# A change to a kernel

A Trainium2 kernel in raw Bass. Each change is traced through the code before it is run; then its result is given, and at the end why.

## The inputs

From the reference program:

~~~python
D_MODEL = 2048
BATCH = 1
SEQ = 256
DEPTH = 1
GRID_W = 64
CTX_LEN = 256
N_MIXERS = 3
N_LAYERS_A = (DEPTH + 2) // N_MIXERS
N_LAYERS_B = (DEPTH + 1) // N_MIXERS
N_LAYERS_C = DEPTH // N_MIXERS
NORM_EPS = 1e-6
ROPE_THETA = 10000.0
SSM_D_INNER = 2 * D_MODEL
SSM_HEAD_DIM = 64
SSM_HEADS = SSM_D_INNER // SSM_HEAD_DIM
SSM_STATE = 128
SSM_GROUPS = 8
SSM_CONV = 3
SSM_CHUNK = 128
SSM_CONV_DIM = SSM_D_INNER + 2 * SSM_GROUPS * SSM_STATE
SSM_IN_DIM = SSM_D_INNER + SSM_CONV_DIM + 2 * SSM_HEADS
HEAD_DIM = 128
WIN_HEADS = D_MODEL // HEAD_DIM
WIN_KV_HEADS = 4
WINDOW = 128
BLOCK = 128
DIFF_HEADS = D_MODEL // (2 * HEAD_DIM)
MOE_GROUPS = 4
MOE_EXPERTS_PER_GROUP = 8
MOE_EXPERTS = MOE_GROUPS * MOE_EXPERTS_PER_GROUP
MOE_TOP_K = 2
MOE_D_FF = D_MODEL // 4
MOE_BLOCK = 128
F32 = jnp.float32
kernel_name = "hybrid_ssd_swa_diffattn_hmoe_dit"
~~~

The reference program's inputs, by name, type and shape:

~~~text
x: float32 [1, 256, 2048]
c: float32 [1, 2048]
ctx: float32 [1, 256, 2048]
c_ctx: float32 [2048]
ada_w: float32 [1, 2048, 12288]
ada_b: float32 [1, 12288]
norm_g: float32 [1, 2, 2048]
ssm_w_in: float32 [1, 2048, 10368]
ssm_conv_w: float32 [1, 3, 6144]
ssm_conv_b: float32 [1, 6144]
ssm_a_log: float32 [1, 2, 64]
ssm_dt_bias: float32 [1, 2, 64]
ssm_d: float32 [1, 64]
ssm_norm_g: float32 [1, 4096]
ssm_w_out: float32 [1, 4096, 2048]
win_w_qkv: float32 [0, 2048, 3072]
win_q_g: float32 [0, 128]
win_k_g: float32 [0, 128]
win_sinks: float32 [0, 16]
win_w_out: float32 [0, 2048, 2048]
diff_w_qkv: float32 [0, 2048, 6144]
diff_q_g: float32 [0, 128]
diff_k_g: float32 [0, 128]
diff_lam: float32 [0, 4, 128]
diff_subln_g: float32 [0, 256]
diff_w_out: float32 [0, 2048, 2048]
moe_w_group: float32 [1, 2048, 4]
moe_b_group: float32 [1, 4]
moe_w_expert: float32 [1, 2048, 32]
moe_b_expert: float32 [1, 32]
moe_w_gate: float32 [1, 32, 2048, 512]
moe_w_up: float32 [1, 32, 2048, 512]
moe_w_down: float32 [1, 32, 512, 2048]
~~~

## The kernel

This version passes the check below. Parts that the changes do not touch are left out, as marked.

~~~python
from contextlib import ExitStack
import numpy as np
import concourse.bass as bass
from concourse import mybir
F32 = mybir.dt.float32
F32R = mybir.dt.float32r
I32 = mybir.dt.int32
U32 = mybir.dt.uint32
ALU = mybir.AluOpType
ACT = mybir.ActivationFunctionType
AX_X = mybir.AxisListType.X
P = 128
EPS = 1e-6
NEG = -1.0e30
CHUNKS = [("B", 0), ("C", 0), ("x", 0), ("z", 0), ("z", 1), ("x", 1), ("z", 2), ("z", 3), ("x", 2), ("x", 3)]
# ... lines 16 to 20 left out
NADA = 8
ADA_STEP = {0: 0, 1: 1, 2: 2, 3: 3, 5: 4, 6: 5, 7: 6, 8: 7}
LOADS = [("w", 0)] + [t for n in range(NCH - 1) for t in [("w", n + 1)] + ([("a", ADA_STEP[n])] if n in ADA_STEP else [])]
RAW = 3
SLOTS = 64
def build(nc, t):
    D = t["x"].shape[2]
    L = t["x"].shape[1]
    LC = t["ctx"].shape[1]
    T = L + LC
    KC = D // P
    TT = L // P
    DI = t["ssm_norm_g"].shape[1]
    IC = DI // P
    HEADS = t["ssm_d"].shape[1]
    CD = t["ssm_conv_w"].shape[2]
    GN = (CD - DI) // 2
    GROUPS = GN // P
    R = HEADS // GROUPS
    GC = IC // GROUPS
# ... lines 41 to 45 left out
    ADA1 = 2 * KC
    ADA2 = 4 * KC
# ... lines 48 to 52 left out
    DT_POS = 4 * NB1 // 2
# ... lines 54 to 57 left out
    HALF = R // 2
# ... lines 59 to 61 left out
    WC = 3 * P
# ... lines 63 to 71 left out
    def w_in_at(g, n):
        kind, c = CHUNKS[n]
        return {"z": Z0 + 512 * g + P * c, "x": X0 + 512 * g + P * c, "B": B0 + P * g, "C": C0 + P * g}[kind]
    def conv_col(g, n):
        kind, c = CHUNKS[n]
        return {"x": GC * g + c, "B": IC + g, "C": IC + GROUPS + g}[kind]
    with ExitStack() as ctx:
        def sb(name, shape, dt=F32):
            return ctx.enter_context(nc.sbuf_tensor(name, shape, dt))
        def sem(name):
            return ctx.enter_context(nc.semaphore(name))
        ident = sb("ident", [P, P])
        ones = sb("ones", [P, P])
# ... lines 85 to 88 left out
        packs = sb("packs", [P, 3, P])
        adab = packs[:, 0, 0:96]
        g0col, g1col = packs[:, 1, 96:112], packs[:, 1, 112:128]
        ngcol = packs[:, 2, 96:128]
        tapc = sb("tapc", [P, 4, 48])
        cvec = sb("cvec", [P, KC, 2])
# ... lines 95 to 97 left out
        sel = sb("sel", [P, 2])
        arow = sb("arow", [P, 512])
# ... lines 100 to 113 left out
        def at(name, kb, shape, dt=F32):
            size = int(np.prod(shape[1:])) * 4
            assert kb * KB + size <= ARENA, name
            return nc.alloc_sbuf_tensor_at(name, shape, dt, offset=base + int(kb * KB))
        hTh = at("hTh", 0, [P, KC, T], F32R)
        hTl = at("hTl", 32, [P, KC, T], F32R)
        raw = at("raw", 64, [P, RAW, D])
        whi = at("whi", 88, [P, 2, D], F32R)
        wlo = at("wlo", 104, [P, 2, D], F32R)
        xtok = at("xtok", 120, [P, 4, 512])
        xdtf = at("xdtf", 128, [P, TT, 512])
        xwf = at("xwf", 132, [P, TT, 512])
        bc = at("bc", 136, [P, R, L])
        ce = at("ce", 144, [P, R, L])
        wts = at("wts", 152, [P, R, WC])
        zs = at("zs", 164, [P, GC, L])
        dx = at("dx", 168, [P, GC, L])
        st = at("st", 172, [P, 2, 512])
# ... lines 132 to 136 left out
        th = at("th", 184, [P, 2, T])
        slx = at("slx", 188, [P, 2, T])
        cbm = at("cbm", 192, [P, 2, WC])
        ybuf = at("ybuf", 195, [P, 2, L])
        xrows = at("xrows", 120, [P, 4, D])
        xnT = at("xnT", 152, [P, KC, T])
        prow = at("prow", 184, [P, 3, P])
        sqr0 = at("sqr0", 186, [P, D])
        dtw = at("dtw", 120, [P, 8, T])
        a1rows = at("a1rows", 186, [P, 2, 512])
        cpad = at("cpad", 194, [P, KC, 32])
        drow = at("drow", 196, [P, HEADS])
        yraw = at("yraw", 0, [P, IC, L])
        yh = at("yh", 32, [P, IC, L], F32R)
# ... lines 151 to 157 stand in the diff
        shift_b = at("shift_b", 180, [P, D])
        x1 = at("x1", 0, [P, TT, D])
        h2 = at("h2", 16, [P, TT, D])
# ... lines 161 to 177 left out
        wt = [at(f"wt{j}", kb, [P, D]) for j, kb in enumerate((88, 96, 104, 112, 152, 160, 168, 176, 120, 128, 136, 144))]
# ... lines 179 to 184 left out
        slot = at("slot", 193.5, [P, P])
        itab = at("itab", 188, [1, 3 * P], I32)
        hdn = at("hdn", 190, [P, FC, SLOTS])
        blkdiag = at("blkdiag", 191, [P, 2, P])
        gtanh = at("gtanh", 191, [P, FC, SLOTS])
        gsil = at("gsil", 192, [P, FC, SLOTS])
# ... lines 191 to 199 stand in the diff
        s_const = sem("s_const")
        s_raw = [sem(f"s_raw{i}") for i in range(RAW)]
        s_ptr = sem("s_ptr")
# ... lines 203 to 210 left out
        s_ada = [sem(f"s_adaq{i}") for i in range(4)]
        s_bT = sem("s_bT")
        s_h = sem("s_h")
        s_hh = sem("s_hh")
        s_hl = sem("s_hl")
# ... lines 216 to 221 stand in the diff
        s_th = sem("s_th")
        s_prod = sem("s_prod")
        s_T = sem("s_T")
# ... lines 225 to 243 left out
        s_ebc = sem("s_ebc")
        s_wts = sem("s_wts")
        s_ce = sem("s_ce")
# ... lines 247 to 265 stand in the diff
        s_yt = sem("s_yt")
        s_yh = sem("s_yh")
        s_yl = sem("s_yl")
        s_a2 = sem("s_a2")
# ... lines 270 to 318 left out
        def a_view(slot):
            return raw[:, slot, :].rearrange("p (k n) -> p k n", k=4)
        def w_view(ring, slot):
            return ring[:, slot, :].rearrange("p (k n) -> p k n", k=KC)
        def raw_of(pos):
            return pos % RAW
        def raw_count(idx3, pos):
            return 16 * (idx3 + pos // RAW + 1)
        POS = {x: i for i, x in enumerate(LOADS)}
        def group_raw(g):
            return PRE // RAW + (len(LOADS) // RAW) * g
        @block.sync
        def _(sp):
            def front_load(pos):
                if pos == DT_POS:
                    src = w_in[:, :, DT0:DT0 + P]
                    sp.dma_start(w_view(raw, pos % RAW), src).then_inc(s_raw[pos % RAW], 16)
                    return
                a = pos - (pos > DT_POS)
                sp.dma_start(a_view(pos % RAW), ada_tile(A1_ORDER[a // 4], a % 4)).then_inc(s_raw[pos % RAW], 16)
            def front_free(pos):
                if pos == DT_POS:
                    sp.wait_ge(s_lo, 1)
                    return
                for i in range(4):
                    sp.wait_ge(s_ada[i], pos - (pos > DT_POS) + 1)
            for pos in range(PRE):
                if pos == RAW:
                    sp.dma_start(xrows[:, 0:2, :], t["x"][0].rearrange("(t p) d -> p t d", p=P)).then_inc(s_x, 16)
                    sp.dma_start(xrows[:, 2:4, :], t["ctx"][0].rearrange("(t p) d -> p t d", p=P)).then_inc(s_x, 16)
                if pos >= RAW:
                    front_free(pos - RAW)
                front_load(pos)
            def slot_free(g, pos, first):
                if pos >= RAW:
                    (kind, n), bg = LOADS[pos - RAW], g
                elif not first:
                    (kind, n), bg = LOADS[pos - RAW + len(LOADS)], g - 1
                else:
                    front_free(PRE - RAW + pos)
                    return
# ... lines 360 to 366 stand in the diff
                    if kind == "w" and CHUNKS[n] == ("z", 0):
                        src = w_in[:, :, bass.ds(g * 256 + g * 256, P)]
                    elif kind == "w":
                        src = w_in[:, :, bass.ds(w_in_at(g, n), P)]
                    else:
                        src = ada_tile(2 * g + (NB1 + n // 4), n % 4)
                    sp.dma_start(a_view(raw_of(pos)) if kind == "a" else w_view(raw, raw_of(pos)), src).then_inc(s_raw[raw_of(pos)], 16)
            group_loads(0, first=True)
            with sp.Fori(1, GROUPS) as g:
                group_loads(g)
            def y_load(g):
                for i in range(2):
# ... lines 379 to 386 stand in the diff
            for k in range(IC):
                if k < RAW:
                    bk, bn = LOADS[len(LOADS) - RAW + k]
# ... lines 390 to 396 stand in the diff
                if k == 2:
                    y_load(GROUPS - 1)
                    sp.wait_ge(s_fin2, IC)
# ... lines 400 to 403 left out
            sp.wait_ge(s_yl, IC)
            sp.wait_ge(s_yss, IC)
# ... lines 406 to 413 left out
            sp.wait_ge(s_wo, IC)
# ... lines 415 to 439 left out
            for q in range(4 * TT):
                nb, tt = q % 4, q // 4
                sp.wait_ge(s_acc2, nblk * (4 * TT) + (4 + q + 1))
                sp.dma_start(t["out"][0, tt * P:(tt + 1) * P, nb * 512:nb * 512 + 512], x1[:, tt, nb * 512:nb * 512 + 512]).then_inc(s_out[q % 2], 16)
# ... lines 444 to 446 left out
        def _(pool):
            pool.memset(ident[:, :], 0.0).then_inc(s_const, 1)
            pool.memset(ones[:, :], 1.0).then_inc(s_const, 1)
# ... lines 450 to 460 left out
            for i in range(2):
                rows = slice(HEADS * i, HEADS * (i + 1))
                pool.dma_start(cum_d[rows, :], dtw[rows, 6, 0:L]).then_inc(s_yst[i], 16)
# ... lines 464 to 470 left out
            def group_io(s):
# ... lines 472 to 474 left out
                for c in range(GC):
                    pool.wait_ge(s_fin2, GC * s + c + 1)
                    pool.dma_start(y_d[bass.ds(512 * s + P * c, P), :], ybuf[:, c % 2, :]).then_inc(s_yst[c % 2], 16)
# ... lines 478 to 487 left out
            pool.wait_ge(s_fin2, IC)
            for i, dst in enumerate((gate_b, shift_b, scale_b)):
                pool.dma_start(dst[:, :], mod_d[KC * i:KC * i + KC, :].rearrange("a b -> (a b)").partition_broadcast(P)).then_inc(s_modb, 16)
            for k in range(IC):
                if k % GC == 0:
                    pool.wait_ge(s_yld[k // GC], 16)
# ... lines 494 to 500 left out
            pool.wait_ge(s_wo, IC)
# ... lines 502 to 509 left out
        def _(act):
            ab = t["ada_b"][0].rearrange("(a b) -> a b", b=P)
            cw = t["ssm_conv_w"][0].rearrange("s (a b) -> (s a) b", b=P)
            col = lambda v: v.rearrange("(a b) -> a b", b=P)
            act.dma_start(prow[96:112, 0, :], col(t["c"][0])).then_inc(s_pack, 16)
            act.dma_start(prow[112:128, 0, :], col(t["c_ctx"])).then_inc(s_pack, 16)
            act.dma_start(prow[0:96, 0, :], ab).then_inc(s_pack, 16)
            act.dma_start(prow[0:96, 1, :], cw[0:96, :]).then_inc(s_pack, 16)
            act.dma_start(prow[96:112, 1, :], col(t["norm_g"][0, 0])).then_inc(s_pack, 16)
            act.dma_start(prow[112:128, 1, :], col(t["norm_g"][0, 1])).then_inc(s_pack, 16)
            act.dma_start(prow[0:48, 2, :], cw[96:144, :]).then_inc(s_pack, 16)
            act.dma_start(prow[48:96, 2, :], col(t["ssm_conv_b"][0])).then_inc(s_pack, 16)
            act.dma_start(prow[96:128, 2, :], col(t["ssm_norm_g"][0])).then_inc(s_pack, 16)
# ... lines 523 to 526 left out
            act.activation(cth[:, :, :], cvec[:, :, :], ACT.Tanh).then_inc(s_cvec, 1)
# ... lines 528 to 536 left out
            for tt in range(4):
                act.activation(xrows[:, tt, :], xrows[:, tt, :], ACT.Copy, scale=rstd[:, tt:tt + 1]).then_inc(s_xn, 1)
            def round_rows(j):
                for k in range(4 * j, 4 * j + 4):
                    act.wait_ge(s_h, 2 * k + 2)
                    act.activation(hTh[:, k, :], xnT[:, k, :], ACT.Copy).then_inc(s_hh, 1)
            def conv_hi(g, n):
                m = NCH * g + (n + 1)
# ... lines 545 to 551 stand in the diff
            act.activation(whi[:, 0, :], raw[:, DT_POS % RAW, :], ACT.Copy).then_inc(s_hi, 1)
            for j in range(1, len(BLOCK_PAIRS)):
                round_rows(j)
            conv_hi(0, 0)
# ... lines 556 to 565 left out
            act.activation(dtw[:, 7, 0:LC], dtw[:, 6, L:T], ACT.Exp, scale=-1.0, bias=tot[:, 0:1]).then_inc(s_dw, 1)
            def tanh_of(g, n):
                w = T if CHUNKS[n][0] in "Bx" else L
                act.wait_ge(s_drain, NCH * g + (n + 1))
                act.activation(th[:, n % 2, 0:w], cv[:, n % 2, 0:w], ACT.Tanh).then_inc(s_th, 1)
            def turn_store(g, n):
                i = TURN_AT[n]
                act.wait_ge(s_T, NTURN * g + (i + 1))
                if n == 0:
                    act.activation(btok[:, :, :], TURN[:, 0:2 * P].rearrange("p (t n) -> p t n", t=2), ACT.Copy).then_inc(s_Tev, 1)
                else:
                    c = CHUNKS[n][1]
                    act.activation(xtok[:, :, P * c:P * c + P], TURN[:, :].rearrange("p (t n) -> p t n", t=4), ACT.Copy).then_inc(s_Tev, 1)
            def decays(s, hf):
                i = 2 * s + (hf + 1)
                act.wait_ge(s_seg, i)
# ... lines 582 to 588 stand in the diff
                for n in range(NCH):
                    if w and n in (4, 9):
                        ada_row(g, n // 9)
                    if w and n + 1 < NCH and not (isinstance(g, int) and g == 0 and n == 0):
                        conv_hi(g, n + 1)
                    if w and n + 1 == NCH:
                        if not (isinstance(g, int) and g == GROUPS - 1):
# ... lines 596 to 602 left out
                    if w and n in CONV_AT:
                        width = T if CHUNKS[n][0] in "Bx" else L
                        act.wait_ge(s_win, NCH * g + (n + 2))
# ... lines 606 to 609 left out
                        col = conv_col(g, n)
                        act.activation(cv[:, n % 2, 0:width], banks[(n + 1) % 2][:, 0:width], ACT.Identity,
                                       scale=tapc[:, 1, bass.ds(col, 1)], bias=tapc[:, 3, bass.ds(col, 1)]).then_inc(s_cvA, 1)
# ... lines 613 to 616 left out
                    if ssd and n == 2:
                        act.wait_ge(s_st, s + 1)
                        act.activation(st[:, 0, :], STK[0][:, :], ACT.Copy)
                        act.activation(st[:, 1, :], STK[1][:, :], ACT.Copy).then_inc(s_stev, 1)
# ... lines 621 to 630 stand in the diff
            steps(GROUPS - 1, True, True)
            steps(GROUPS, False, True)
            for k in range(IC):
                if k % GC == 0:
                    act.wait_ge(s_yld[k // GC], 16)
                act.activation(yh[:, k, :], yraw[:, k, :], ACT.Copy, scale=ngcol[:, k:k + 1]).then_inc(s_yh, 1)
                m = M_OUT + k
                act.wait_ge(s_raw[(OUT0 + k) % RAW], 16 * ((OUT0 + k) // RAW + 1))
                if k >= 2:
                    act.wait_ge(s_wo, k - 1)
                act.activation(whi[:, m % 2, :], raw[:, (OUT0 + k) % RAW, :], ACT.Copy).then_inc(s_hi, 1)
# ... lines 642 to 649 left out
            for k in range(1, KC, 2):
                act.wait_ge(s_h2t, k + 1)
                act.activation(h2T[:, k, :], banks[k % 2][:, 0:L], ACT.Copy).then_inc(s_h2tA, 1)
            for tt in range(TT):
                act.activation(h2h[:, tt, :], h2[:, tt, :], ACT.Copy).then_inc(s_h2h, 1)
# ... lines 655 to 661 left out
            for k in range(1, KC, 2):
                act.wait_ge(s_xg, k + 1)
                act.activation(xgT[:, k, 0:ROWS], banks[4 + k % 4][:, :], ACT.Copy).then_inc(s_xgA, 1)
            act.wait_ge(s_tab, 1)
            nblk = act.value_load(itab[0:1, 2 * P:2 * P + 1], min_val=2, max_val=P)
            def expert(b):
                for h in range(2):
                    act.wait_ge(s_gu[h], b * NQ + NQ)
                act.activation(gsb[:, :], banks[0][:, :], ACT.Copy).then_inc(s_gc, 1)
# ... lines 671 to 677 left out
        def _(dve):
            chained = [0]
            def ch(ins):
                chained[0] += 1
                ins.then_inc(s_v, 1)
                dve.wait_ge(s_v, chained[0])
# ... lines 684 to 692 left out
            dve.tensor_copy(cpad[:, :, 0:2], cvec[:, :, :]).then_inc(s_cvec, 1)
            dve.tensor_reduce(sel[:, :], ident[:, :].rearrange("p (i s) -> p s i", s=32)[:, 0:2, :], AX_X, ALU.add).then_inc(s_cvec, 1)
# ... lines 695 to 701 left out
            def ada_rows(n):
                blk = A1_ORDER[n]
                for i in range(4):
                    dve.wait_ge(s_ada[i], 4 * n + 4)
# ... lines 706 to 724 left out
            def rest(k):
                dve.wait_ge(s_hh, k + 1)
                dve.tensor_tensor(hTl[:, k, :], xnT[:, k, :], hTh[:, k, :].bitcast(F32), ALU.subtract).then_inc(s_hl, 1)
# ... lines 728 to 733 left out
            def lo(m, slot, raw_tile, free=True):
                dve.wait_ge(s_hi, m + 1)
                if free:
                    dve.wait_ge(s_win, m - 1)
                dve.tensor_tensor(wlo[:, slot, :], raw_tile, whi[:, slot, :].bitcast(F32), ALU.subtract).then_inc(s_lo, 1)
            def conv_lo(g, n):
                lo(NCH * g + (n + 1), (n + 1) % 2, raw[:, raw_of(POS[("w", n)]), :],
                   free=not (isinstance(g, int) and g == 0 and n == 0))
            ada_rows(2)
            ada_rows(3)
            lo(0, 0, raw[:, DT_POS % RAW, :], free=False)
            modulated(1)
            for j in range(2, len(BLOCK_PAIRS)):
# ... lines 747 to 752 stand in the diff
            dve.wait_ge(s_win, 1)
            dve.wait_ge(s_pack, 16 * SMALL)
            dve.tensor_scalar(dtw[:, X, :], banks[0][:, :], dtb[:, 0:1], None, ALU.add).then_inc(s_dtx, 1)
# ... lines 756 to 776 left out
            dve.tensor_tensor(dtw[:, WX, 0:LC], dtw[:, WX, 0:LC], dtw[:, SP_, L:T], ALU.mult).then_inc(s_dec, 1)
# ... lines 778 to 781 left out
            def store(g, n):
                kind, c = CHUNKS[n]
# ... lines 784 to 790 left out
                else:
                    i = NTURN * g + TURN_BEFORE[n]
                    if not (isinstance(g, int) and (g == 0 and TURN_BEFORE[n] <= 0)):
                        dve.wait_ge(s_T, i)
                    dst, w = slx[:, n % 2, :], T
                dve.scalar_tensor_tensor(dst, th[:, n % 2, 0:w], 1.0, cv[:, n % 2, 0:w], ALU.add, ALU.mult).then_inc(s_prod, 1)
                if kind == "B":
                    if not (isinstance(g, int) and g == 0):
# ... lines 799 to 801 left out
            def skip_term(g, n):
                c = CHUNKS[n][1]
                dve.wait_ge(s_prod, NCH * g + (n + 1))
                dve.tensor_scalar(dx[:, c, :], slx[:, n % 2, 0:L], dcol[:, bass.ds(GC * g + c, 1)], None, ALU.mult).then_inc(s_dx, 1)
            def differences(s, hf):
# ... lines 807 to 813 stand in the diff
                        j0, j1 = (tokg[:, 2 + j, d, HALF * hf + r:HALF * hf + r + 1] for j in range(2))
                        if d == 0:
                            a, b = (0, 2 * P, 0, L), (2 * P, WC, P, L)
                        else:
                            a, b = (0, P, 0, P), (P, WC, 0, L)
                        for (o0, o1, i0, i1), cj in ((a, j0), (b, j1)):
                            last = dve.tensor_scalar(wts[:, q, o0:o1], bc[:, q, i0:i1], cj, 0.0, ALU.subtract, ALU.min)
                last.then_inc(s_seg, 1)
            def weights(s, hf):
# ... lines 823 to 825 left out
                for d in range(2):
                    w = wts[:, d * HALF:(d + 1) * HALF, :]
# ... lines 828 to 831 left out
                dve.tensor_tensor(ce[:, :, :], ce[:, :, :], cT2[:, :].unsqueeze(1).broadcast_to([P, R, L]), ALU.mult).then_inc(s_ce, 1)
            def scaled_x(s):
# ... lines 834 to 837 left out
                def heads(v):
                    return v.rearrange("p t (r e) -> p t r e", r=R)
                lat, con = heads(xtok[:, 0:2, :]), heads(xtok[:, 2:4, :])
                dve.tensor_tensor(heads(xdtf[:, :, :]), lat, by(0, 0), ALU.mult)
                dve.tensor_tensor(heads(xwf[:, :, :]), con, by(4, 0), ALU.mult)
# ... lines 843 to 849 stand in the diff
                dve.wait_ge(s_fin1, GC * s + (c + 1))
                dve.tensor_tensor(ybuf[:, c % 2, :], ybuf[:, c % 2, :], zs[:, c, :], ALU.mult).then_inc(s_fin2, 1)
            def masked(g):
# ... lines 853 to 856 left out
                dve.tensor_tensor(cbm[:, 0, 2 * P:WC], c1[:, P:L], tri_up[:, :], ALU.mult)
                dve.tensor_tensor(cbm[:, 1, 0:P], c0[:, 0:P], tri_lo[:, :], ALU.mult)
                dve.tensor_copy(cbm[:, 1, P:2 * P], c1[:, 0:P])
                dve.tensor_tensor(cbm[:, 1, 2 * P:WC], c1[:, P:L], tri_lo[:, :], ALU.mult).then_inc(s_cbm, 1)
            def drain(g, n):
                kind = CHUNKS[n][0]
                slot, bank = n % 2, banks[(n + 1) % 2]
                if kind == "z":
                    dve.wait_ge(s_win, NCH * g + (n + 2))
                    dve.tensor_scalar(cv[:, slot, 0:L], bank[:, 0:L], 0.5, None, ALU.mult).then_inc(s_drain, 1)
# ... lines 867 to 870 left out
                col = conv_col(g, n)
# ... lines 872 to 878 left out
            def steps(g, w, ssd):
                s = g - 1
                for n in range(NCH):
# ... lines 882 to 885 left out
                    if ssd and n == 0:
                        dve.tensor_copy(tokg[:, :, :, :], tokm[:, :, :, bass.ds(R * s, R)]).then_inc(s_tg, 1)
# ... lines 888 to 907 left out
                    if w and n == 7:
                        skip_term(g, 5)
                    if ssd and n in (1, 5):
# ... lines 911 to 937 stand in the diff
            with dve.Fori(1, GROUPS - 1) as g:
# ... lines 939 to 949 stand in the diff
                dve.wait_ge(s_yh, k + 1)
                dve.scalar_tensor_tensor(yl[:, k, :], yraw[:, k, :], ngcol[:, k:k + 1], yh[:, k, :].bitcast(F32),
                                         ALU.mult, ALU.subtract).then_inc(s_yl, 1)
                m = M_OUT + k
                dve.wait_ge(s_hi, m + 1)
                if k >= 2:
                    dve.wait_ge(s_wo, k - 1)
                dve.tensor_tensor(wlo[:, m % 2, :], raw[:, (OUT0 + k) % RAW, :], whi[:, m % 2, :].bitcast(F32),
                                  ALU.subtract).then_inc(s_lo, 1)
            dve.wait_ge(s_wo, IC)
            dve.wait_ge(s_modb, 48)
            dve.wait_ge(s_yss, IC)
            for q in range(8):
                tt, nb = q // 4, slice(q % 4 * 512, q % 4 * 512 + 512)
                dve.tensor_tensor(h2[:, tt, nb], banks[q][:, :], gate_b[:, nb], ALU.mult).then_inc(s_x1a, 1)
# ... lines 965 to 972 left out
            for q in range(8):
                tt, nb = q // 4, slice(q % 4 * 512, q % 4 * 512 + 512)
# ... lines 975 to 1069 left out
            def rows_of(start):
                dve.tensor_copy(xe[:, :, :], xgT[:, :, bass.ds(start, SLOTS)]).then_inc(s_xe, 1)
# ... lines 1072 to 1076 left out
            dve.tensor_scalar(blkdiag[:, 1, :], ident[:, :], rs[:, COL, 4:5], None, ALU.mult).then_inc(s_diag, 1)
# ... lines 1078 to 1087 left out
            def add_rows(b, tt):
                for nb in range(4):
                    cols = slice(512 * nb, 512 * nb + 512)
                    dve.wait_ge(s_cm[nb % 2], b * (2 * TT) + (2 * tt + nb // 2 + 1))
                    dve.tensor_tensor(x1[:, tt, cols], x1[:, tt, cols], banks[(1, 3, 6, 7)[nb]][:, :], ALU.add).then_inc(s_acc2, 1)
            def expert(b):
                both = banks[2][:, :].rearrange("p (f h n) -> p f h n", f=FC, h=2)
                first = isinstance(b, int)
# ... lines 1096 to 1119 left out
            dve.sem_inc(s_acc2, 12)
# ... lines 1121 to 1126 left out
        def _(pe):
# ... lines 1128 to 1132 left out
            def ada_block(n):
                if n >= 2:
                    pe.wait_ge(s_a1e, n - 1)
                for q in range(4):
                    a = 4 * n + q
                    pos = a + (a >= DT_POS)
                    pe.wait_ge(s_raw[pos % RAW], 16 * (pos // RAW + 1))
                    for i in range(4):
                        k = 4 * q + i
                        pe.matmul(banks[5 + n % 2][32 * i:32 * i + 32, :], cpad[:, k, :], a_view(pos % RAW)[:, i, :],
                                  start=(q == 0), stop=(q == 3), tile_position=(0, 32 * i)).then_inc(s_ada[i], 1)
            def ada_turn(n):
                blk = A1_ORDER[n]
                pe.wait_ge(s_a1e, n + 1)
                for j in range(4):
                    a = 4 * blk + j
                    last = pe.matmul(ADAK[:, 2 * a:2 * a + 2], a1rows[:, n % 2, P * j:P * j + P], sel[:, :], start=True, stop=True)
                last.then_inc(s_a1T, 1)
            def dt_part(j):
                wh, wl = w_view(whi, 0), w_view(wlo, 0)
                pe.wait_ge(s_lo, 1)
# ... lines 1154 to 1160 stand in the diff
            pe.wait_ge(s_cvec, 4)
            ada_block(0)
            ada_turn(0)
            for k in range(KC):
                if k >= 2:
                    pe.wait_ge(s_xte, k - 1)
                for tt in range(4):
                    if k == 0:
                        pe.wait_ge(s_xn, tt + 1)
                    last = pe.transpose(banks[k % 2][:, P * tt:P * tt + P], xrows[:, tt, P * k:P * k + P], ident[:, :])
# ... lines 1171 to 1174 left out
            for j in range(1, len(BLOCK_PAIRS)):
                for n in (2 * j, 2 * j + 1):
                    ada_block(n)
# ... lines 1178 to 1188 stand in the diff
                pe.wait_ge(s_dec, 1)
                for i, (q, a) in enumerate(((4, 0), (4, P), (6, 0), (6, P))):
                    pe.transpose(banks[3][:, P * i:P * i + P], dtw[:, q, a:a + P], ident[:, :])
                for i in range(2):
                    last = pe.transpose(banks[4][:, P * i:P * i + P], dtw[:, 7, P * i:P * i + P], ident[:, :])
                last.then_inc(s_dtT, 1)
                pe.wait_ge(s_tokm, 1)
            def turn(g, n):
                i = NTURN * g + TURN_AT[n]
                pe.wait_ge(s_prod, NCH * g + (n + 1))
                if not (isinstance(g, int) and g == 0 and n == 0):
# ... lines 1200 to 1207 left out
            def states(s):
                pe.wait_ge(s_xd, s + 1)
                pe.wait_ge(s_cbm, s + 1)
                for d in range(2):
                    for j in range(2):
                        rhs = xwf[:, j, :] if d == 0 else xtok[:, 2 + j, :]
                        last = pe.matmul(STK[d][:, :], btok[:, j, :], rhs, start=(j == 0), stop=(j == 1))
                last.then_inc(s_st, 1)
            def y_chunk(s, c):
                hf = c // 2
                pe.wait_ge(s_wts, 2 * s + (hf + 1))
                pe.wait_ge(s_ce, 2 * s + (hf + 1))
# ... lines 1220 to 1238 stand in the diff
                if not (isinstance(g, int) and g == 0):
                    pe.wait_ge(s_stev, g)
# ... lines 1241 to 1260 stand in the diff
                        turn(s, (8, 9)[n])
                    if ssd and n == 2:
                        states(s)
                    if w and n in (2, 4, 7):
                        turn(g, {2: 0, 4: 2, 7: 5}[n])
                    if ssd and n in (3, 6):
                        y_chunk(s, 0 if n == 3 else 2)
# ... lines 1268 to 1300 stand in the diff
            for tt in range(TT):
                last = pe.matmul(banks[0][:, tt:tt + 1], ysq[:, 1, P * tt:P * tt + P], ones[:, 0:1], start=True, stop=True)
            last.then_inc(s_yt, 1)
            pe.wait_ge(s_h2, TT)
            for k in range(KC):
                if k >= 2:
                    pe.wait_ge(s_h2tV if k % 2 == 0 else s_h2tA, k // 2)
                for tt in range(TT):
                    last = pe.transpose(banks[k % 2][:, P * tt:P * tt + P], h2[:, tt, P * k:P * k + P], ident[:, :])
# ... lines 1310 to 1339 left out
            def combine(b, tt):
                pe.wait_ge(s_gTb, b * 2)
                pe.wait_ge(s_osb, b * 2)
                for nb in range(4):
                    rows = slice(SLOTS * (nb % 2), SLOTS * (nb % 2) + SLOTS)
                    pe.wait_ge(s_acc2, b * (4 * TT) + (4 * tt + nb + 1))
                    pe.matmul(banks[(1, 3, 6, 7)[nb]][:, :], gTb[rows, P * tt:P * tt + P], osb[rows, nb // 2, :],
                              start=True, stop=True).then_inc(s_cm[nb % 2], 1)
            def expert(b):
                first = isinstance(b, int)
# ... lines 1350 to 1360 left out
                if first:
# ... lines 1362 to 1364 left out
                    pe.matmul(banks[6][:, 0:2 * P], ones[:, :], blkdiag[:, :, :].rearrange("p i n -> p (i n)"), start=True, stop=True).then_inc(s_tbl, 1)
# ... lines 1366 to 1384 left out
            for h in range(2):
                pe.sem_inc(s_cm[h], 2 * TT)
# ... lines 1387 to 1410 left out
~~~

## The check

Each version is built for the chip and then run in the instruction-level simulator with its race detector on. The run must end, and the outputs must be finite and agree with the reference within bounds. A version can fail by a data race, a semaphore race, a deadlock, NaN or inf, wrong values, a read of memory that it has not written, or a refusal by the build. The simulator fills memory that was never written with NaN and refuses most reads of bytes that still belong to an earlier tile.

## Change 1, to the kernel above

~~~diff
--- before.py
+++ after.py
@@ -151,7 +151,6 @@
         yl = at("yl", 120, [P, IC, L], F32R)
         ysq = at("ysq", 152, [P, 2, L])
         a2row = at("a2row", 154, [ADA2, P])
-        ada2 = at("ada2", 157, [P, ADA2])
         a2c = at("a2c", 156, [P, ADA2])
         gate_b = at("gate_b", 164, [P, D])
         scale_b = at("scale_b", 172, [P, D])
@@ -191,9 +190,9 @@
         banks = [ctx.enter_context(nc.psum_tensor(f"bank{i}", [P, 512], F32)) for i in range(8)]
         TURN, CBK, STK = banks[3], banks[4], [banks[5], banks[4]]
         ADAK = banks[2]
+        ADAC = banks[2][:, 0:16]
         cum_d = nc.dram_tensor("cum_d", (P, L), F32, kind="Internal").ap()
         y_d = nc.dram_tensor("y_d", (DI, L), F32, kind="Internal").ap()
-        mod2_d = nc.dram_tensor("mod2_d", (ADA2 // 4, 512), F32, kind="Internal").ap()
         mod_d = nc.dram_tensor("mod_d", (ADA2, P), F32, kind="Internal").ap()
         s_pack = sem("s_pack")
         s_x = sem("s_x")
@@ -216,6 +215,7 @@
         s_hi = sem("s_hi")
         s_lo = sem("s_lo")
         s_win = sem("s_win")
+        s_wh = sem("s_wh")
         s_drain = sem("s_drain")
         s_cvA = sem("s_cvA")
         s_cvB = sem("s_cvB")
@@ -247,19 +247,16 @@
         s_xd = sem("s_xd")
         s_st = sem("s_st")
         s_stev = sem("s_stev")
-        s_y = sem("s_y")
+        s_y = [sem(f"s_y{h}") for h in range(2)]
         s_fin1 = sem("s_fin1")
         s_fin2 = sem("s_fin2")
         s_yst = [sem(f"s_yst{i}") for i in range(2)]
         s_a1e = sem("s_a1e")
         s_a1T = sem("s_a1T")
-        s_acc = sem("s_acc")
-        s_ada2 = sem("s_ada2")
+        s_azero = sem("s_azero")
         s_asum = sem("s_asum")
         s_adaev = sem("s_adaev")
         s_ads = sem("s_ads")
-        s_a2in = sem("s_a2in")
-        s_a2p = sem("s_a2p")
         s_yld = [sem(f"s_yld{i}") for i in range(GROUPS)]
         s_ysq = sem("s_ysq")
         s_yss = sem("s_yss")
@@ -360,7 +357,8 @@
                 if kind == "w":
                     sp.wait_ge(s_lo, NCH * bg + (n + 2))
                 else:
-                    sp.wait_ge(s_ada2, NADA * bg + (n + 1))
+                    for i in range(4):
+                        sp.wait_ge(s_ada[i], NADA * bg + (ADA1 + n + 1))
             def group_loads(g, first=False):
                 for pos, (kind, n) in enumerate(LOADS):
                     slot_free(g, pos, first)
@@ -379,8 +377,6 @@
                     sp.wait_ge(s_yst[i], 16 * 2 * (g + 1) + 16)
                 sp.dma_start(yraw[:, GC * g:GC * g + GC, :],
                              y_d[512 * g:512 * g + 512, :].rearrange("(c p) t -> p c t", p=P)).then_inc(s_yld[g], 16)
-            sp.wait_ge(s_ads, 16 * 2 * GROUPS)
-            sp.dma_start(arow[0:ADA2, 0:P], mod2_d.rearrange("a (b p) -> (a b) p", p=P)).then_inc(s_a2in, 16)
             sp.wait_ge(s_win, M_OUT)
             for g in range(GROUPS - 1):
                 y_load(g)
@@ -390,7 +386,8 @@
                     if bk == "w":
                         sp.wait_ge(s_lo, NCH * (GROUPS - 1) + bn + 2)
                     else:
-                        sp.wait_ge(s_ada2, NADA * (GROUPS - 1) + bn + 1)
+                        for i in range(4):
+                            sp.wait_ge(s_ada[i], NADA * (GROUPS - 1) + ADA1 + bn + 1)
                 else:
                     sp.wait_ge(s_lo, M_OUT + k - RAW + 1)
                 sp.dma_start(raw[:, (OUT0 + k) % RAW, :], w_out[k]).then_inc(s_raw[(OUT0 + k) % RAW], 16)
@@ -545,7 +542,7 @@
                 pos = POS[("w", n)]
                 act.wait_ge(s_raw[raw_of(pos)], raw_count(group_raw(g), pos))
                 if not (isinstance(g, int) and g == 0 and n == 0):
-                    act.wait_ge(s_win, m - 1)
+                    act.wait_ge(s_wh, m - 1)
                 act.activation(whi[:, (n + 1) % 2, :], raw[:, raw_of(pos), :], ACT.Copy).then_inc(s_hi, 1)
             round_rows(0)
             act.wait_ge(s_raw[DT_POS % RAW], 16 * (DT_POS // RAW + 1))
@@ -582,7 +579,8 @@
                 act.activation(wts[:, :, :], wts[:, :, :], ACT.Exp).then_inc(s_expw, 1)
                 act.wait_ge(s_bc, 32 * i)
                 if hf == 1:
-                    act.wait_ge(s_y, GC * s + 2)
+                    for h in range(2):
+                        act.wait_ge(s_y[h], GC * s + 2)
                 act.activation(ce[:, :, :], bc[:, :, :], ACT.Exp).then_inc(s_ebc, 1)
             def steps(g, w, ssd):
                 s = g - 1
@@ -621,10 +619,11 @@
                     if w and n in (2, 4, 7):
                         turn_store(g, {2: 0, 4: 2, 7: 5}[n])
             def ada_row(g, j):
-                act.wait_ge(s_asum, 2 * g + (j + 1))
-                act.activation(arow[0:1, :], ADAK[0:1, :], ACT.Copy).then_inc(s_adaev, 1)
-                act.wait_ge(s_adaev, 2 * g + (j + 1))
-                act.dma_start(mod2_d[bass.ds(2 * g + j, 1), :], arow[0:1, :]).then_inc(s_ads, 16)
+                for i in range(4):
+                    act.wait_ge(s_ada[i], NADA * g + (ADA1 + 4 * j + 4))
+                if not (isinstance(g, int) and g == 0 and j == 0):
+                    act.wait_ge(s_asum, 2 * g + j)
+                act.activation(arow[:, :], ADAK[:, :], ACT.Copy).then_inc(s_adaev, 1)
             steps(0, True, False)
             with act.Fori(1, GROUPS - 1) as g:
                 steps(g, True, True)
@@ -747,6 +746,7 @@
                 ada_rows(2 * j)
                 ada_rows(2 * j + 1)
                 modulated(j)
+            dve.memset(ADAK[:, :], 0.0).then_inc(s_azero, 1)
             conv_lo(0, 0)
             conv_lo(0, 1)
             X, E, U, LN, SP_, LA, CUM, WX = range(8)
@@ -807,7 +807,8 @@
                 i = 2 * s + (hf + 1)
                 dve.wait_ge(s_bc, 32 * i)
                 if hf == 1:
-                    dve.wait_ge(s_y, GC * s + 2)
+                    for h in range(2):
+                        dve.wait_ge(s_y[h], GC * s + 2)
                 for d in range(2):
                     for r in range(HALF):
                         q = d * HALF + r
@@ -843,7 +844,8 @@
                 dve.tensor_tensor(lat, lat, by(0, 1), ALU.mult)
                 dve.tensor_tensor(con, con, by(4, 1), ALU.mult).then_inc(s_xd, 1)
             def finish(s, c):
-                dve.wait_ge(s_y, GC * s + (c + 1))
+                for h in range(2):
+                    dve.wait_ge(s_y[h], GC * s + (c + 1))
                 dve.wait_ge(s_dx, GC * s + (c + 1))
                 dve.wait_ge(s_yst[c % 2], 32 * s + (16 * (c // 2) + 16))
                 dve.tensor_tensor(ybuf[:, c % 2, :], banks[6 + c % 2][:, 0:L], dx[:, c, :], ALU.add).then_inc(s_fin1, 1)
@@ -911,27 +913,18 @@
                         weights(s, n // 5)
                     if w and n == 8:
                         masked(g)
-                    if w and n in ADA_STEP:
-                        ada_tile_sum(g, ADA_STEP[n])
+                    if w and n == 5:
+                        ada_columns(g, 0)
                     if w:
                         drain(g, n)
+                    if w and n == 9:
+                        ada_columns(g, 1)
                     if ssd and n == 1:
                         scaled_x(s)
-            def ada_tile_sum(g, n):
-                pos = POS[("a", n)]
-                dve.wait_ge(s_raw[raw_of(pos)], raw_count(group_raw(g), pos))
-                if n % 4 == 0 and not (isinstance(g, int) and g == 0 and n == 0):
-                    dve.wait_ge(s_ads, 32 * g + 4 * n)
-                for i in range(4):
-                    rows, ck = a_view(raw_of(pos))[:, i, :], cvec[:, 4 * (n % 4) + i, 0:1]
-                    if n % 4 == 0 and i == 0:
-                        last = dve.tensor_scalar(arow[:, :], rows, ck, None, ALU.mult)
-                    else:
-                        dve.wait_ge(s_acc, 32 * g + (4 * n + i))
-                        last = dve.scalar_tensor_tensor(arow[:, :], rows, ck, arow[:, :], ALU.mult, ALU.add)
-                    last.then_inc(s_acc, 1)
-                dve.wait_ge(s_acc, 32 * g + (4 * n + 4))
-                dve.sem_inc(s_ada2, 1)
+            def ada_columns(g, j):
+                dve.wait_ge(s_asum, 2 * g + (j + 1))
+                col = packs[:, 0, bass.ds(GROUPS * g + (ADA1 + 4 * j), 4)]
+                dve.tensor_tensor(col, ADAC[:, 8 * j:8 * j + 8:2], col, ALU.add).then_inc(s_ads, 1)
             dve.wait_ge(s_tokm, 1)
             dve.wait_ge(s_const, 6)
             steps(0, True, False)
@@ -939,11 +932,10 @@
                 steps(g, True, True)
             steps(GROUPS - 1, True, True)
             steps(GROUPS, False, True)
-            dve.wait_ge(s_a2p, 1)
-            ch(dve.tensor_tensor(ada2[:, :], banks[3][:, 256:256 + ADA2], adab[:, ADA1:ADA1 + ADA2], ALU.add))
-            dve.tensor_copy(a2c[:, :], ada2[:, :]).then_inc(s_a2, 1)
+            dve.wait_ge(s_ads, 2 * GROUPS)
+            dve.tensor_copy(a2c[:, :], adab[:, ADA1:ADA1 + ADA2]).then_inc(s_a2, 1)
             dve.wait_ge(s_a2, 1)
-            dve.scalar_tensor_tensor(a2c[:, 2 * KC:3 * KC], ada2[:, 2 * KC:3 * KC], 1.0, g1col, ALU.add, ALU.mult).then_inc(s_a2, 1)
+            dve.scalar_tensor_tensor(a2c[:, 2 * KC:3 * KC], a2c[:, 2 * KC:3 * KC], 1.0, g1col, ALU.add, ALU.mult).then_inc(s_a2, 1)
             dve.wait_ge(s_a2T, 1)
             dve.tensor_copy(a2row[:, :], banks[3][0:ADA2, 0:P]).then_inc(s_a2r, 1)
             for k in range(IC):
@@ -1154,7 +1146,9 @@
                 for k in range(4 * j, 4 * j + 4):
                     pe.wait_ge(s_hl, k + 1)
                     pe.matmul(banks[0][:, :], wh[:, k, :], hTh[:, k, :], start=(k == 0), stop=False)
-                    pe.matmul(banks[0][:, :], wh[:, k, :], hTl[:, k, :], start=False, stop=False)
+                    last = pe.matmul(banks[0][:, :], wh[:, k, :], hTl[:, k, :], start=False, stop=False)
+                    if k == KC - 1:
+                        last.then_inc(s_wh, 1)
                     last = pe.matmul(banks[0][:, :], wl[:, k, :], hTh[:, k, :], start=False, stop=(k == KC - 1))
                 if j == len(BLOCK_PAIRS) - 1:
                     last.then_inc(s_win, 1)
@@ -1178,11 +1172,14 @@
                     ada_turn(n)
                 dt_part(j - 1)
             dt_part(len(BLOCK_PAIRS) - 1)
-            def project(bank, slot, width, inc):
+            def project(bank, slot, width, inc, m):
                 wh, wl = w_view(whi, slot), w_view(wlo, slot)
                 for k in range(KC):
                     pe.matmul(bank[:, 0:width], wh[:, k, :], hTh[:, k, 0:width], start=(k == 0), stop=False)
-                    pe.matmul(bank[:, 0:width], wh[:, k, :], hTl[:, k, 0:width], start=False, stop=False)
+                    last = pe.matmul(bank[:, 0:width], wh[:, k, :], hTl[:, k, 0:width], start=False, stop=False)
+                last.then_inc(s_wh, 1)
+                pe.wait_ge(s_lo, m + 1)
+                for k in range(KC):
                     last = pe.matmul(bank[:, 0:width], wl[:, k, :], hTh[:, k, 0:width], start=False, stop=(k == KC - 1))
                 last.then_inc(inc, 1)
             def dt_turn():
@@ -1220,19 +1217,21 @@
                 pe.wait_ge(s_stev, s + 1)
                 if c >= 2:
                     pe.wait_ge(s_fin1, GC * s + (c - 1))
-                for r in (2 * c, 2 * c + 1):
-                    o = banks[6 + c % 2][64 * (r % 2):64 * (r % 2) + 64, 0:L]
-                    hs = slice(64 * r, 64 * r + 64)
-                    for d in range(2):
-                        q = d * HALF + r % HALF
-                        pe.matmul(o, st[:, d, hs], ce[:, q, :], start=(d == 0), stop=False)
-                        if d == 0:
-                            pe.matmul(o, xdtf[:, 0, hs], wts[:, q, 0:2 * P], start=False, stop=False)
-                            pe.matmul(o[:, P:L], xdtf[:, 1, hs], wts[:, q, 2 * P:WC], start=False, stop=False)
-                        else:
-                            pe.matmul(o[:, 0:P], xtok[:, 0, hs], wts[:, q, 0:P], start=False, stop=False)
-                            last = pe.matmul(o, xtok[:, 1, hs], wts[:, q, P:WC], start=False, stop=True)
-                last.then_inc(s_y, 1)
+                heads = []
+                for h in range(2):
+                    r = 2 * c + h
+                    heads.append((banks[6 + c % 2][64 * h:64 * h + 64, 0:L], slice(64 * r, 64 * r + 64), r % HALF))
+                for d in range(2):
+                    for o, hs, r in heads:
+                        pe.matmul(o, st[:, d, hs], ce[:, d * HALF + r, :], start=(d == 0), stop=False)
+                for o, hs, r in heads:
+                    pe.matmul(o, xdtf[:, 0, hs], wts[:, r, 0:2 * P], start=False, stop=False)
+                for o, hs, r in heads:
+                    pe.matmul(o[:, P:L], xdtf[:, 1, hs], wts[:, r, 2 * P:WC], start=False, stop=False)
+                for o, hs, r in heads:
+                    pe.matmul(o[:, 0:P], xtok[:, 0, hs], wts[:, HALF + r, 0:P], start=False, stop=False)
+                for h, (o, hs, r) in enumerate(heads):
+                    pe.matmul(o, xtok[:, 1, hs], wts[:, HALF + r, P:WC], start=False, stop=True).then_inc(s_y[h], 1)
             def c_times_b(g):
                 pe.wait_ge(s_bT, g + 1)
                 pe.wait_ge(s_prod, NCH * g + 2)
@@ -1241,20 +1240,35 @@
                 for j in range(2):
                     last = pe.matmul(CBK[:, L * j:L * j + L], bT[:, P * j:P * j + P], cT[:, :], start=True, stop=True)
                 last.then_inc(s_cb, 1)
+            def ada_tile_sum(g, j):
+                pos = POS[("a", j)]
+                pe.wait_ge(s_raw[raw_of(pos)], raw_count(group_raw(g), pos))
+                if j % 4 == 0:
+                    if isinstance(g, int) and g == 0 and j == 0:
+                        pe.wait_ge(s_azero, 1)
+                    else:
+                        pe.wait_ge(s_ads, 2 * g + j // 4)
+                for i in range(4):
+                    pe.matmul(ADAK[32 * i:32 * i + 2, :], cvec[:, 4 * (j % 4) + i, :], a_view(raw_of(pos))[:, i, :],
+                              start=(j % 4 == 0), stop=(j % 4 == 3), tile_position=(0, 32 * i)).then_inc(s_ada[i], 1)
+            def ada_columns(g, j):
+                pe.wait_ge(s_adaev, 2 * g + (j + 1))
+                for i in range(4):
+                    last = pe.matmul(ADAC[:, 8 * j + 2 * i:8 * j + 2 * i + 2], arow[:, P * i:P * i + P], sel[:, :], start=True, stop=True)
+                last.then_inc(s_asum, 1)
             def steps(g, w, ssd):
                 s = g - 1
                 for n in range(NCH):
                     if w:
                         m = NCH * g + (n + 1)
                         pe.wait_ge(s_hi, m + 1)
-                        pe.wait_ge(s_lo, m + 1)
                         if isinstance(g, int) and g == 0 and n == 0:
                             pass
                         elif isinstance(g, int) and g == 0 and n == 1:
                             pe.wait_ge(s_dtx, 1)
                         else:
                             pe.wait_ge(s_drain, NCH * g + (n - 1))
-                        project(banks[(n + 1) % 2], (n + 1) % 2, T if CHUNKS[n][0] in "Bx" else L, s_win)
+                        project(banks[(n + 1) % 2], (n + 1) % 2, T if CHUNKS[n][0] in "Bx" else L, s_win, m)
                         if isinstance(g, int) and g == 0 and n == 1:
                             dt_turn()
                     if ssd and n in (0, 1):
@@ -1268,33 +1282,33 @@
                         y_chunk(s, 1 if n == 3 else 3)
                     if w and n == 7:
                         c_times_b(g)
-                    if w and n in (3, 8):
-                        pe.wait_ge(s_acc, 32 * g + (16 if n == 3 else 32))
-                        pe.matmul(ADAK[0:1, :], ones[:, 0:1], arow[:, :], start=True, stop=True).then_inc(s_asum, 1)
+                    if w and n in ADA_STEP:
+                        ada_tile_sum(g, ADA_STEP[n])
+                    if w and n in (4, 9):
+                        ada_columns(g, n // 9)
             steps(0, True, False)
             with pe.Fori(1, GROUPS - 1) as g:
                 steps(g, True, True)
             steps(GROUPS - 1, True, True)
             steps(GROUPS, False, True)
-            pe.wait_ge(s_a2in, 16)
             pe.wait_ge(s_Tev, NTURN * GROUPS)
-            pe.transpose(banks[3][:, 256:256 + ADA2], arow[0:ADA2, 0:P], ident[0:ADA2, 0:ADA2]).then_inc(s_a2p, 1)
             pe.wait_ge(s_a2, 2)
             pe.transpose(banks[3][0:ADA2, 0:P], a2c[:, :], ident[:, :]).then_inc(s_a2T, 1)
-            pe.wait_ge(s_adaev, 2 * GROUPS)
             pe.wait_ge(s_stev, GROUPS)
             pe.wait_ge(s_a2r, 1)
             pe.wait_ge(s_fin1, IC)
             for k in range(IC):
                 m = M_OUT + k
-                pe.wait_ge(s_yl, k + 1)
-                pe.wait_ge(s_lo, m + 1)
-                for tt in range(TT):
-                    ys_, yls = yh[:, k, P * tt:P * tt + P], yl[:, k, P * tt:P * tt + P]
-                    for a, ring, first, final in ((ys_, whi, True, False), (ys_, wlo, False, False), (yls, whi, False, True)):
+                for ys_, seen, ring in ((yh, s_yh, whi), (yl, s_yl, whi), (yh, s_lo, wlo)):
+                    if ring is wlo:
+                        pe.wait_ge(s_lo, m + 1)
+                    else:
+                        pe.wait_ge(seen, k + 1)
+                        pe.wait_ge(s_hi, m + 1)
+                    for tt in range(TT):
                         for nb in range(4):
-                            last = pe.matmul(banks[4 * tt + nb][:, :], a, ring[:, m % 2, 512 * nb:512 * nb + 512],
-                                             start=(k == 0 and first), stop=(k == IC - 1 and final))
+                            last = pe.matmul(banks[4 * tt + nb][:, :], ys_[:, k, P * tt:P * tt + P], ring[:, m % 2, 512 * nb:512 * nb + 512],
+                                             start=(k == 0 and ys_ is yh and ring is whi), stop=(k == IC - 1 and ring is wlo))
                 last.then_inc(s_wo, 1)
             pe.wait_ge(s_yss, IC)
             pe.wait_ge(s_x1a, 1)
~~~

### Trace

1. Hunks, in order.
   - `ada2` goes; `a2c` stays at 156 KB.
   - `ADAC = banks[2][:, 0:16]` is new; `mod2_d` goes.
   - `s_wh`, `s_azero` are new; `s_y` becomes two semaphores; `s_acc`, `s_ada2`, `s_a2in`, `s_a2p` go.
   - SP frees ada slots on the four `s_ada[i]`; the `mod2_d` reload into `arow` goes.
   - `conv_hi` waits on `s_wh` instead of `s_win`.
   - ACT `decays` and DVE `differences`, `finish` wait on both `s_y`.
   - `ada_row` copies all of bank 2 into `arow`.
   - DVE zeroes bank 2; DVE's `ada_tile_sum` becomes `ada_columns`, adding into `packs`.
   - The tail builds `a2c` from `adab`.
   - `dt_part`, `project` increment `s_wh`; `project` waits `s_lo` midway.
   - `y_chunk` interleaves two heads.
   - PE gains `ada_tile_sum`, `ada_columns`; the output projection is reordered.

2. Constants. KC=16, GROUPS=8, GC=4, R=8, HALF=4, IC=32, NCH=10, ADA1=32, ADA2=64. The front performs eight `ada_block` calls, each adding 4 to every `s_ada[i]`: 32, equal to ADA1. Tile j of group g then brings it to 32+8g+j+1. SP's wait `NADA * bg + (ADA1 + n + 1)` matches. At the end, `LOADS[15..17]` are a6, w9, a7; waits are 95, `s_lo` 81, and 96. The final value is 96.

3. Ada arithmetic. A tile's matmul i puts a two-row product at partitions 32i and 32i+1 of bank 2, with `start` on j%4==0 and `stop` on 3. Do four open groups in one bank clear each other? The Trainium skill's PSUM page says a first matmul clears only the bank times the quadrants it writes; these are quadrants 0 to 3 separately. The contraction block is `cvec[:, 4*(j%4)+i, :]` against view row i, the same k as in `ada_block`. The stationary operand has 2 columns, F32, at column tile 32i, agreeing with the output's start.

4. Unwritten partitions. `ada_row` copies 128 partitions while matmuls give data to only eight. `dve.memset(ADAK[:, :], 0.0)` fills the rest; PE's first tile waits `s_azero`, and ACT waits for PE. Later, `ADAC` leaves finite numbers in columns 0:16 of the other rows. `sel[p, s]` is 1 only where p%32 equals s, so those rows multiply by zero. No NaN arises.

5. Columns. `ADAC[:, 8j+2i : +2]` receives the sum over quadrants of `arow[:, 128i+p]`, s=0 for `c`. DVE takes `8j:8j+8:2`, four columns, and adds them at 8g+32+4j. The loaded block is 8+2g+j, whose first 128-wide column is 32+8g+4j. For g=7, j=1 that is 92..95, inside 96. One operand is PSUM and the others SBUF, which is legal.

6. Bank 2 ordering. g=3: tile 0 waits `s_ads` 6; tile 4 waits 7, the increment of DVE's (3,0) read. ACT's copy waits all `s_ada` at 32+24+4=60, then 64. PE `ada_columns` waits `s_adaev` 7, then 8. ACT's overwrite of `arow` waits `s_asum` 6, then 7, so PE has read it. Each cross-engine pair on the bank has a wait, so collision is excluded. For g=0, the memset follows `modulated` on DVE; the body of `modulated` is left out, but printed `ada_turn` writes end before the last of it is consumed.

7. Do the new waits form a cycle? ACT step 4 waits for PE's end of step 3; PE's end of step 4 waits for that ACT copy; DVE step 5 waits for PE's end of step 4; PE's end of step 5 waits for DVE step 5. PE's projection 5 precedes its tile 4, so ACT and DVE get `s_win` for step 5 without it. At step 9: tile 7 ran at step 8, then ACT, PE, and DVE after `drain`. For slots: w3 needs a0 (PE step 0), w8 needs a4 (PE step 5, needed at ACT step 7), w9 needs a5 (step 6), next w0 needs a6 (step 7, needed at step 9). No cycle appears in printed lines.

8. The sharpest suspicion: `conv_hi(m)` overwrites `whi` slot m%2 after `s_wh >= m-1`, yet DVE's `lo(m-2)` also reads that slot. Formerly `s_win` implied that `lo` had run; `s_wh` does not, since `project` waits `s_lo` only after its increment. What else orders it? `conv_hi` also waits for the raw load, and SP issued that load only after freeing every position up to pos-3. Weight positions are 0,1,3,5,7,9,10,12,14,16, then 18,19. Position of w(n-2) against pos-3: w2: 0≤0; w3: 1≤2; w4: 3≤4; w5: 5≤6; w6: 7≤7; w7: 9≤9; w8: 10≤11; w9: 12≤13; next w0: 14≤15; next w1: 16≤16. Each is freed by `sp.wait_ge(s_lo, NCH * bg + (n + 2))`, that very `lo`. For m=2 the predecessor is the dt tile: `front_free` covers DT_POS=16 with `s_lo` 1. The chain holds, with no margin in some places.

9. The first two output tiles follow `sp.wait_ge(s_win, M_OUT)`; from k=2, ACT and DVE wait `s_wo` k-1. `wlo` still waits `s_win` m-1. In `dt_part`, the increment at k=15 follows every `wh` read.

10. Starting projection 0 on `s_hi` alone writes bank 1 earlier. The front transposes used bank 1 last at k=15; `dt_part(3)` waited `s_hl` 16, which derives from `xnT[:, 15]`, already evacuated.

11. `y_chunk`: heads sit in partitions 0:64 and 64:128, different quadrants, so each d=0 `start` clears only its own bits. d=1's `st` product accumulates before the `wts` terms; the set of terms equals the old one, with indices `r` and `HALF + r`. Each last matmul increments its own `s_y[h]`, and all printed readers wait for both at the old counts.

12. Tail. DVE waits `s_ads` 16, copies into `a2c`, waits `s_a2` 1, and scales in place. `a2c` (156 KB) lies under `wts` (152..164); final `finish` waited both `s_y` at 32, after PE's last `wts` read. PE's `s_a2` 2 covers the DVE reads of bank 2, replacing the removed `s_adaev` wait; PE itself waited the last `s_adaev` in `ada_columns`.

13. Output projection. `start` falls only on k=0, yh with whi, once per bank across eight banks; `stop` on k=31 with wlo. The three products are unchanged. Waits are `s_yh`, `s_yl`, `s_hi`, `s_lo`. `s_wo` rides the last `wlo` matmul, so slot release is sound. Banks 0 and 1 were drained before `s_a2r`, which follows DVE's steps; 3 to 7 have their own waits.

14. Weighing: no fault is found. The riskiest access is ACT's early overwrite of `whi`, closed by SP's `s_lo` wait in `slot_free` through the raw load. Residual risk lies in left-out lines and in small-column matmul legality. The forecast is that the version passes.

Verdict before the run: it passes the check (chance of passing: 84 in 100).

### Result

The version passed the check. It also gave the right result on a Trainium2 chip.

## Why change 1 passed

A near version failed with a data race:

~~~text
PsumBankConflict: PSUM bank conflict (core 0): PE WRITE(bank6) and the earlier DVE READ(bank6) both use PSUM bank 6, partitions 0-31, and nothing orders them: the earlier instruction is DVE instruction #209 and engine PE is only synchronized with DVE instructions through #208.
Prior Instruction I-2395 : DVE TensorTensor wait:S[s_yst0]>=R[DVE_tmp_2392] out=[dt.float32@ybuf_71_set:[[512, 128], [1, 256]]] in=[dt.float32@bank6_set:[[512, 128], [1, 256]], dt.float32@dx_61_set:[[1024, 128], [1, 256]]] op=AluOpType.add  update:S[s_fin1]++1
[cut]
~~~

From that version to this one:

~~~diff
--- before.py
+++ after.py
@@ -191,5 +191,5 @@
         TURN, CBK, STK = banks[3], banks[4], [banks[5], banks[4]]
         ADAK = banks[2]
-        ADAC = banks[6][:, L:L + 16]
+        ADAC = banks[2][:, 0:16]
         cum_d = nc.dram_tensor("cum_d", (P, L), F32, kind="Internal").ap()
         y_d = nc.dram_tensor("y_d", (DI, L), F32, kind="Internal").ap()
@@ -914,8 +914,10 @@
                     if w and n == 8:
                         masked(g)
+                    if w and n == 5:
+                        ada_columns(g, 0)
                     if w:
                         drain(g, n)
-                    if w and n in (6, 9):
-                        ada_columns(g, n // 9)
+                    if w and n == 9:
+                        ada_columns(g, 1)
                     if ssd and n == 1:
                         scaled_x(s)
@@ -1246,5 +1248,5 @@
                         pe.wait_ge(s_azero, 1)
                     else:
-                        pe.wait_ge(s_adaev, 2 * g + j // 4)
+                        pe.wait_ge(s_ads, 2 * g + j // 4)
                 for i in range(4):
                     pe.matmul(ADAK[32 * i:32 * i + 2, :], cvec[:, 4 * (j % 4) + i, :], a_view(raw_of(pos))[:, i, :],
@@ -1252,6 +1254,4 @@
             def ada_columns(g, j):
                 pe.wait_ge(s_adaev, 2 * g + (j + 1))
-                if not (isinstance(g, int) and g == 0):
-                    pe.wait_ge(s_ads, 2 * g + (j - 1))
                 for i in range(4):
                     last = pe.matmul(ADAC[:, 8 * j + 2 * i:8 * j + 2 * i + 2], arow[:, P * i:P * i + P], sel[:, :], start=True, stop=True)
@@ -1285,5 +1285,5 @@
                     if w and n in ADA_STEP:
                         ada_tile_sum(g, ADA_STEP[n])
-                    if w and n in (5, 9):
+                    if w and n in (4, 9):
                         ada_columns(g, n // 9)
             steps(0, True, False)
~~~

The risky access is PE's `ADAC` write. In the near version it went to `banks[6][:, L:L + 16]`, columns disjoint from the `banks[6 + c % 2][:, 0:L]` that `finish` reads. The skill's PSUM page says two engines collide by bank and quadrant, whatever the columns.

The message names a DVE add with `wait:S[s_yst0]`, a bank 6 input and `update:S[s_fin1]`: `finish` for an even chunk. PE was ordered only through DVE #208, one short of it. The near `ada_columns` waited on `s_adaev` and an older `s_ads`, never on `s_fin1`. The PE instruction is not named. It is likely the `ADAC` matmul at step 5, after chunks 0 and 1.

Here `ADAC = banks[2][:, 0:16]`, so `finish` no longer shares its bank. The bank's users form a chain. ACT's copy waits on the four `s_ada`. PE's columns wait `pe.wait_ge(s_adaev, 2 * g + (j + 1))`. DVE's read waits on `s_asum`. The next tile group waits `pe.wait_ge(s_ads, 2 * g + j // 4)`. Since tile 4 at step 5 needs that read, PE's columns move to step 4 and DVE's read goes ahead of `drain` at step 5.

The early `whi` overwrite is held by the `s_lo` waits that SP makes, in order, no later than the raw load that the overwrite needs; where the slot to be freed held an ada tile, SP waits on the four `s_ada` there, and the `s_lo` wait came at an earlier load.

The trace in hindsight. The forecast was right. Step 6 decided it, by following bank 2 through `s_ada`, `s_adaev`, `s_asum` and `s_ads`; step 7 showed that the new waits make no cycle, and step 8 closed the `whi` reuse through SP's loads. Step 6 rested on the left-out body of `modulated` for the order of the memset after the front's bank 2 use, and step 2 took the count of front blocks from lines partly left out. The simulator pass settles both doubts for the check, and the legality of the two-column matmuls with it; the separate chip run gave the right result.

To carry over. When a small matmul result is parked in spare columns of a PSUM bank, list every engine that touches any column of that bank and check a wait between each pair. When the result moves to another bank, check that the new waits and their loop steps form no cycle.
